# A change to a kernel

A Trainium2 kernel in raw Bass. Each change is traced through the code before it is run; then its result is given, and at the end why.

## The inputs

From the reference program:

~~~python
D_MODEL = 1024
BATCH = 1
SEQ = 1024
DEPTH = 1
GRID_W = 64
CTX_LEN = 256
D_MIX = D_MODEL
D_ATTN = D_MIX // 2
D_CONV = D_MIX - D_ATTN
HEAD_DIM = 64
N_HEADS = D_ATTN // HEAD_DIM
WIN_H = 8
WIN_W = 16
CONV_K = 3
ROPE_THETA = 10000.0
RMS_EPS = 1e-6
SPLIT_POINTS = (D_ATTN, 2 * D_ATTN, 3 * D_ATTN, 4 * D_ATTN,
                4 * D_ATTN + D_CONV, 4 * D_ATTN + 2 * D_CONV, 4 * D_ATTN + 3 * D_CONV)
D_IN = 4 * D_ATTN + 4 * D_CONV
MEM_LEN = 256
N_DIFF_HEADS = 4
DIFF_V_DIM = 2 * HEAD_DIM
N_FOX_HEADS = 8
N_MEM_HEADS = 4
MEM_HEAD_DIM = D_MODEL // N_MEM_HEADS
D_FF = 4 * D_MODEL
N_BUCKETS = 32
MAX_DISTANCE = 128
Q_BLOCK = 128
EPS = 1e-6
DIFF_QK_W = N_DIFF_HEADS * 2 * HEAD_DIM
DIFF_V_W = N_DIFF_HEADS * DIFF_V_DIM
FOX_W = N_FOX_HEADS * HEAD_DIM
IN_SPLITS = [DIFF_QK_W, DIFF_QK_W, DIFF_V_W, FOX_W, FOX_W, FOX_W, N_FOX_HEADS, D_MODEL, D_MODEL]
IN_COLS = int(sum(IN_SPLITS))
IN_OFFSETS = [int(v) for v in np.cumsum(IN_SPLITS)[:-1]]
def setup_inputs(seed=0):
    out = dict(first_inputs(seed))
    for name, value in second_inputs(seed + 1).items():
        if name != "x":
            out[name + "_2"] = value
    return out
def setup_inputs(seed=0):
    import zlib
    import numpy as np
    out = dict(_drawn_inputs(seed))
    spreads = {}
    factors = {'ctx': 3.772,
     'b_ada': 5.406,
     'q_norm_g': 8.0,
     'k_norm_g': 8.0,
     'rpb': 8.0,
     'conv_b': 8.0,
     'lambda_q1_2': 8.0,
     'lambda_k1_2': 3.299,
     'lambda_q2_2': 2.8,
     'g_subln_2': 7.045,
     'g_mix_2': 3.27,
     'g_mem_q_2': 8.0,
     'g_mem_kv_2': 8.0,
     'g_mlp_2': 8.674,
     'g_final_2': 8.732}
    for name, (base, spread) in spreads.items():
        noise = np.random.default_rng([zlib.crc32(name.encode()), seed]).standard_normal(out[name].shape)
        drawn = base * np.exp(spread * noise) if base else spread * noise
        out[name] = __import__('jax').numpy.asarray(drawn.astype(out[name].dtype))
    for name, factor in factors.items():
        out[name] = (out[name] * factor).astype(out[name].dtype)
    return out
~~~

## The kernel

This version passes the check below. Parts that the changes do not touch are left out, as marked.

~~~python
import math
from contextlib import ExitStack
import numpy as np
import concourse.bass as bass
from concourse import mybir
F = mybir.dt.float32
R = mybir.dt.float32r
ALU = mybir.AluOpType
ACT = mybir.ActivationFunctionType
AX = mybir.AxisListType
P = 128
D = 1024
T = 1024
C = 256
KT = D // P
NT = T // P
CT = C // P
BANK = 512
# ... lines 19 to 21 left out
NEG = -1.0e30
# ... lines 23 to 35 left out
FILL = {n: i for i, n in enumerate(
    ["x0", "ctx", "mix", "mem", "x1", "y", "merged", "x2", "memo", "x3"])}
NORM = {n: i for i, n in enumerate(["x0", "ctx", "mem", "x1", "x2", "x3", "final"])}
SCALED = {n: i for i, n in enumerate(["x0", "mem", "x1"])}
# ... lines 40 to 44 left out
CHUNKS = 8
V_NORM, V_MIXG, V_MEMQ, V_MEMKV, V_MLPG, V_FIN, V_BADA = 0, 8, 16, 24, 32, 40, 48
V_QG, V_KG, V_CW, V_CB, V_SUB, V_BF = 72, 73, 74, 86, 90, 91
V_SEL = V_BF + 8
V_COLS = V_SEL + 4
C_ID, C_TRI, C_ONE, C_BD = 0, 128, 256, 384
C_COLS = 512
# ... lines 52 to 55 left out
SEMS = """small_in ada_in0 ada_in1 ada_in2 ada_used ada_rows ada_turned x_in rows_in rope_in fl_in
raw_in0 raw_in1 w_hi w_split tile_done c_sig ada_step const_ready sq_ready
# ... lines 58 to 62 left out
half_done cv_step conv_done conv_out lin_evac xres_in0 xres_in1 spilled fl_proj fl_z fl_exp
fl_cum fl_out lam_step op_hi op_lo strip_in df_scores df_logits df_probs
df_inv df_comb df_pt df_pt_hi df_pt_lo df_pv df_osh df_out df_ms df_rstd df_normed df_ot df_done
# ... lines 66 to 72 stand in the diff
         "wv_done": ("fx_scores", 64), "u_copied": ("na_pt_lo", 64), "ev_read": ("fx_logits", 64),
         "a_turn": ("fx_probs", 64), "set_hi": ("fx_pt", 64), "set_lo": ("fx_pt_hi", 64),
# ... lines 75 to 81 stand in the diff
    with ctx:
        S = {n: ctx.enter_context(nc.semaphore(n)) for n in SEMS}
        S.update({n: S[old] for n, (old, _) in AGAIN.items()})
        LEFT = {n: left for n, (_, left) in AGAIN.items()}
        def alloc(stack, name, shape, dt=F):
            return stack.enter_context(nc.sbuf_tensor(name, shape, dt))
        vec = alloc(ctx, "vec", [P, V_COLS])
        con = alloc(ctx, "con", [P, C_COLS])
        mod = alloc(ctx, "mod", [P, 24, 2])
        gs = alloc(ctx, "gs", [P, KT, 2])
# ... lines 92 to 101 left out
        st = ExitStack()
# ... lines 103 to 105 left out
        act_hi = alloc(ctx, "act_hi", [P, KT, T], R)
        act_lo = alloc(ctx, "act_lo", [P, KT, T], R)
        res = alloc(ctx, "res", [P, KT, T])
        raw = alloc(ctx, "raw", [P, 2, KT, P])
        st = ExitStack()
# ... lines 111 to 113 left out
        w_hi = alloc(ctx, "w_hi", [P, 2, KT, P], R)
        w_lo = alloc(ctx, "w_lo", [P, 2, KT, P], R)
        stage = alloc(ctx, "stage", [P, 2, T])
        ps = ctx.enter_context(nc.psum_tensor("ps", [P, 8 * BANK], F))
        ident = con[:, C_ID:C_ID + P]
        tri = con[:, C_TRI:C_TRI + P]
        ones = con[:, C_ONE:C_ONE + P]
        bd64 = con[:, C_BD:C_BD + P]
        st1 = ExitStack()
        rs16 = alloc(st1, "rs16", [P, 2, NT])
        st = ExitStack()
        ada = alloc(st, "ada", [P, 4, KT, BANK])
        cond = alloc(st, "cond", [P, KT, 2])
        csig = alloc(st, "csig", [P, KT, 2])
        cond4 = alloc(st, "cond4", [P, KT, 4])
        zero = alloc(st, "zero", [P, P])
        mrow = alloc(st, "mrow", [P, 2, BANK])
        acc0b = alloc(st, "acc0b", [P, T])
        cstat = alloc(st, "cstat", [P, CT])
        st.close()
        st = ExitStack()
        gate_w = alloc(st, "gate_w", [P, 4, D])
        st.close()
        pt_hi = alloc(st1, "pt_hi", [P, PT_SLOTS, 2 * P], R)
        pt_lo = alloc(st1, "pt_lo", [P, PT_SLOTS, 2 * P], R)
        band_u1 = alloc(st1, "band_u1", [P, 14 * GRID_W])
        st = ExitStack()
        hc_hi = alloc(st, "hc_hi", [P, KT, C], R)
        hc_lo = alloc(st, "hc_lo", [P, KT, C], R)
        st.close()
        st = ExitStack()
        ctxT = alloc(st, "ctxT", [P, CT, D])
        st.close()
        st = ExitStack()
        cvr = alloc(st, "cvr", [P, 3, T])
        st.close()
        qp = alloc(st1, "qp", [P, 2, T], R)
        qr = alloc(st1, "qr", [P, 2, T], R)
        st = ExitStack()
# ... lines 153 to 155 left out
        kh = alloc(st1, "kh", [P, 2, T + C], R)
        kl = alloc(st1, "kl", [P, 2, T + C], R)
        vst = alloc(st1, "vst", [P, NT, 2, 2, HD], R)
        vct = alloc(st1, "vct", [P, CT, 2, 2, HD], R)
        band_u = [res[:, 3, 0:BAND_COLS], band_u1[:, 0:BAND_COLS]]
        rope_sb = alloc(st1, "rope_sb", [P, 2, T])
# ... lines 162 to 168 stand in the diff
        tA, tB, tC, tD = (res[:, j, :] for j in (4, 5, 6, 7))
        kraw, ksq, krs, vraw = (stage[:, 0, C * j:C * (j + 1)] for j in range(4))
# ... lines 171 to 174 left out
        qs = alloc(st4, "qs", [P, 2, T], R)
        va = alloc(st4, "va", [P, NT, 2, P], R)
        strip = alloc(st4, "strip", [P, T])
        pb = alloc(st4, "pb", [P, 2, T])
        p8_hi = alloc(st4, "p8_hi", [P, NT, 2 * P], R)
        p8_lo = alloc(st4, "p8_lo", [P, NT, 2 * P], R)
# ... lines 181 to 190 left out
        st = ExitStack()
        acc = alloc(st, "acc", [P, T])
        wfl = alloc(st, "wfl", [P, KT, 8])
        wfl_both = alloc(st, "wfl_both", [P, KT, 40], R)
# ... lines 195 to 201 left out
        w3 = alloc(st, "w3", [P, 3, 2, KT, P], R)
        st.close()
        dkh = alloc(st4, "dkh", [P, 2, T], R)
        dkl = alloc(st4, "dkl", [P, 2, T], R)
        st4.close()
        st = ExitStack()
        y_first = alloc(st, "y_first", [P, 2, T], R)
# ... lines 209 to 213 left out
        st = ExitStack()
# ... lines 215 to 224 left out
        st = ExitStack()
# ... lines 226 to 237 left out
        st = ExitStack()
# ... lines 239 to 260 left out
        SETS = [(X_HI[i][h], X_LO[i][h], X_WHOLE[i][h]) for i in range(7) for h in range(2)]
# ... lines 262 to 332 left out
        negc_dram = nc.dram_tensor("negc_dram", [8, T], F).ap()
# ... lines 334 to 337 left out
        NB = {"x0": (res, T, act_hi, act_lo, acc0b), "ctx": (ctxF, C, hc_hi, hc_lo, None),
# ... lines 339 to 364 left out
        def bank(b, c0=0, c1=BANK):
            return ps[:, b * BANK + c0:b * BANK + c1]
# ... lines 367 to 382 left out
        def pv_blocks(p):
            both = [(2 + j, 2 * p + j, 0, 2 * P) for j in range(2)]
            first = [(4, 2 * p - 1, 0, P)] if p > 0 else []
            second = [(4, 2 * p + 2, P, 2 * P)] if p < NT // 2 - 1 else []
            return both + first + second
# ... lines 388 to 394 left out
        MIX_HI = [[act_hi[:, k, 0:BANK], act_hi[:, k, BANK:T]] for k in range(KT)]
# ... lines 396 to 404 left out
        def fx_o(m):
            return bank(6, 2 * P * (m % 2), 2 * P * (m % 2) + 2 * P)
# ... lines 407 to 414 stand in the diff
        def _(sp):
            sp.dma_start(vec[:, :], small).then_inc(S["small_in"], 16)
            sp.dma_start(con[:, :], consts[:, 0:C_COLS]).then_inc(S["small_in"], 16)
# ... lines 418 to 421 left out
                sp.dma_start(raw[:, idx % 2, :, :], w_stream[idx].rearrange("p (k c) -> p k c", k=KT)
                             ).then_inc(S[f"raw_in{idx % 2}"], 16)
# ... lines 424 to 451 stand in the diff
            sp.wait_ge(S["ada_in1"], 32)
            sp.dma_start(gate_c, bcast(cond_dram, D)).then_inc(S["ada_in0"], 16)
# ... lines 454 to 472 left out
            def corner_kept(n):
                sp.wait_ge(S["a_sq"], 4 * n + 1)
                sp.dma_start(a_dram[n][:, 6, :], z22).then_inc(S["kept_22"], 16)
            def plain_kept(n):
                sp.wait_ge(S["a_sq"], 4 * n + (3 if n else 4))
                sp.dma_start(a_dram[n][:, 1:5:3, :], stage[:, :, 0:BANK]).then_inc(S["kept_z"], 16)
            def turned_kept(n):
                sp.wait_ge(S["a_turn"], LEFT["a_turn"] + 4 * n + 4)
                sp.dma_start(a_dram[n][:, 0:3:2, :], sq3[:, 1, :].rearrange("p (a c) -> p a c", a=2)
                             ).then_inc(S["kept_t"], 16)
                sp.dma_start(a_dram[n][:, 3, :], z12).then_inc(S["kept_t"], 16)
                sp.dma_start(a_dram[n][:, 5, :], turn4).then_inc(S["kept_t"], 16)
            def last_turned_kept():
                sp.wait_ge(S["a_turn"], LEFT["a_turn"] + 4 * PAIRS)
                sp.dma_start(a_dram[PAIRS - 1][:, 0:3:2, :], stage[:, :, BANK:T]).then_inc(S["kept_t"], 16)
                sp.dma_start(a_dram[PAIRS - 1][:, 3:6:2, :], stage[:, :, 0:BANK]).then_inc(S["kept_t"], 16)
            def set_load(q, j):
# ... lines 490 to 495 left out
                if j == 0:
                    sp.wait_ge(S["kept_22"], LEFT["kept_22"] + 16 * (2 * q + 2))
                    sp.wait_ge(S["kept_z"], 16 * (2 * q + 2))
                    sp.wait_ge(S["kept_t"], 48 * (2 * q + 2) if q < CHUNKS - 1 else 48 * PAIRS - 16)
# ... lines 500 to 541 left out
            for c in range(2):
                x = slice(c * BANK, (c + 1) * BANK)
                for k in range(len(POOL_ROWS[c]), KT):
# ... lines 545 to 551 stand in the diff
                if in_turn:
                    pool.wait_ge(S["w_split"], 2 * h + s)
                pool.wait_ge(S[f"raw_in{s}"], 16 * h + 16)
# ... lines 555 to 742 left out
        def _(act):
# ... lines 744 to 753 left out
            def norm_rms(name):
                r, w, b = NORM[name], NB[name][1], STAT_BANK[name]
                act.wait_ge(S["ss_ready"], r + 1)
                nc.scalar.activation(rt[:, 8 * (r % 2):8 * (r % 2) + w // P], bank(b, 0, w // P), ACT.Sqrt,
                                     bias=eps[:, 0:1], scale=1.0 / D).then_inc(S["rms_ready"], 1)
            def norm_hi(name, meanwhile={}, buf=stage):
                r, f = SCALED[name], FILL[name]
                w, hi = NB[name][1:3]
                for k in range(KT):
                    for other in meanwhile.get(k, []):
                        other()
                    act.wait_ge(S["scaled"], 8 * r + k + 1)
                    if shift(name, k) is None:
                        nc.scalar.activation(hi[:, k, :], buf[:, k % 2, 0:w], ACT.Copy
                                             ).then_inc(S["hi_ready"], 1)
                    else:
                        nc.scalar.activation(hi[:, k, :], buf[:, k % 2, 0:w], ACT.Identity,
                                             bias=shift(name, k)).then_inc(S["hi_ready"], 1)
            def gained_hi(name, k):
                nc.scalar.activation(act_hi[:, k, :], res[:, k, :], ACT.Copy, scale=gain(name, k)
                                     ).then_inc(S["hi_ready"], 1)
            act.wait_ge(S["small_in"], 48)
            nc.scalar.activation(csig[:, :, :], cond[:, :, :], ACT.Sigmoid).then_inc(S["c_sig"], 1)
# ... lines 777 to 786 stand in the diff
                nc.scalar.activation(act_lo_f[:, k, :], res[:, k, :], ACT.Square).then_inc(S["sq_ready"], 1)
            def cond_kept():
                act.wait_ge(S["c_sig"], 2)
                act.dma_start(cond_dram.rearrange("k p -> p k"), cond4[:, :, 0], allow_slow_non_contiguous=True
                              ).then_inc(S["ada_in1"], 16)
            for k in range(KT):
# ... lines 793 to 798 stand in the diff
                                     ).then_inc(S["sq_ready" if t == 0 else "ss_ready"], 8 if t == 0 else 1)
            def ctx_rms():
                act.wait_ge(S["sq_ready"], 16)
                act.wait_ge(S["ss_ready"], 2)
                nc.scalar.activation(rt[:, 8:8 + CT], cstat[:, :], ACT.Sqrt, bias=eps[:, 0:1], scale=1.0 / D
                                     ).then_inc(S["rms_ready"], 1)
            def ctx_gained(k):
# ... lines 806 to 813 stand in the diff
                act.wait_ge(S["ctx_scaled"], 13 + 4 * a)
                nc.scalar.activation(hc_hi[:, 4 * a:4 * a + 4, :], ctxF[:, 4 * a:4 * a + 4, :], ACT.Copy
# ... lines 816 to 819 left out
            def mix_pair(i, last_pair, first=False):
# ... lines 821 to 824 left out
                def head_rms(n):
                    act.wait_ge(S["qk_ss"], 2 * i + (n + 1))
                    nc.scalar.activation(hr[:, n, :], bank(2 * n, 0, 2 * NT), ACT.Sqrt, bias=eps[:, 0:1],
# ... lines 828 to 835 left out
                act.wait_ge(S["ada_in1"], 32)
# ... lines 837 to 848 left out
                nc.scalar.activation(krs, bank(6, C, 2 * C), ACT.Sqrt, bias=eps[:, 0:1],
# ... lines 850 to 881 left out
                def exp_unit(u):
# ... lines 883 to 885 left out
                    nc.scalar.activation(stage[:, u % 2, 0:w], stage[:, u % 2, 0:w], ACT.Exp,
                                         bias=nm[:, u % 2:u % 2 + 1], scale=-1.0,
# ... lines 888 to 1042 left out
            nc.scalar.activation(ef[:, :, :], ef[:, :, :], ACT.Ln, bias=one[:, 0:1]).then_inc(S["fl_exp"], 1)
# ... lines 1044 to 1073 left out
            def mix_pass(i, last_pass):
# ... lines 1075 to 1078 left out
                act.dma_start(strip[:, :], strip_t[bass.ds(i, 1)].rearrange("o p c -> (o p) c")
                              ).then_inc(S["strip_in"], 16)
# ... lines 1081 to 1112 left out
                def exp_map(u, m):
# ... lines 1114 to 1116 left out
                    nc.scalar.activation(buf[:, u % 2, 0:n], buf[:, u % 2, 0:n], ACT.Exp,
                                         bias=nm[:, c:c + 1], scale=-1.0,
# ... lines 1119 to 1160 left out
                for a in range(2):
                    row = negc_dram[bass.ds(2 * i + a, 1), :]
                    act.dma_start(nck[a], row.to_broadcast([P, T])).then_inc(S["fx_ck_in"], 16)
# ... lines 1164 to 1169 left out
                def exp_fox(u):
# ... lines 1171 to 1173 left out
                    nc.scalar.activation(stage[:, u % 2, 0:n], stage[:, u % 2, 0:n], ACT.Exp,
                                         bias=nm[:, u % 2:u % 2 + 1], scale=-1.0,
# ... lines 1176 to 1284 left out
            def q_half(h, src):
                n, c, x = h // 4, h // 2 % 2, slice((h % 2) * BANK, (h % 2 + 1) * BANK)
                if n >= 2:
                    act.wait_ge(S["mm_scores"], 8 * (n - 1))
# ... lines 1289 to 1296 left out
            def row_hi(k):
                act.wait_ge(S["mm_out"], 2 * (k // 2) + 2)
                act.wait_ge(S["tile_done"], T_MQ + 8)
                nc.scalar.activation(act_hi[:, k, :], res[:, k, :], ACT.Copy).then_inc(S["band_step"], 1)
            def half_out(g):
# ... lines 1302 to 1307 left out
                else:
                    act.wait_ge(S["tile_done"], T_MQ + 8)
                    nc.scalar.activation(act_hi[:, 6:8, x], src, ACT.Copy).then_inc(S["hi_ready"], 7 if g == 6 else 1)
# ... lines 1311 to 1413 left out
            def squared(n, c):
                z = ((z22, z11, z21, z12) if n else (z22, z11, z12, z21))[c]
                act.wait_ge(S["a_relu"], 4 * n + c + 1)
                nc.scalar.activation(z, z, ACT.Square).then_inc(S["a_sq"], 1)
            def set_high(q, j):
                hi, _, whole = SETS[7 * (q % 2) + j]
# ... lines 1420 to 1482 left out
            def final_rms(c):
                act.wait_ge(S["ss_ready"], r + 1 + c)
                nc.scalar.activation(rt[:, 8 * (r % 2) + 4 * c:8 * (r % 2) + 4 * c + 4], bank(6 + c, 0, 4), ACT.Sqrt,
                                     bias=eps[:, 0:1], scale=1.0 / D).then_inc(S["rms_ready"], 1)
            def wide(c):
                act.wait_ge(S["spread_again"], LEFT["spread_again"] + c + 1)
                nc.scalar.activation(wide_rstd[c], bank(6 + c), ACT.Copy).then_inc(S["rstd_wide"], 1)
            def pool_row_out(c, k):
                x = slice(c * BANK, (c + 1) * BANK)
                act.wait_ge(S["y_scaled"], LEFT["y_scaled"] + len(POOL_ROWS[0]) * c + POOL_ROWS[c].index(k) + 1)
                act.dma_start(y_t[:, k, x], res[:, k, x]).then_inc(S["y_out"], 16)
# ... lines 1494 to 1512 left out
        def _(dve):
# ... lines 1514 to 1535 left out
            def norm_scale(name, buf=stage, meanwhile={}):
                src, w, hi, lo, _ = NB[name]
# ... lines 1538 to 1563 left out
            nc.vector.memset(eps[:, :], EPS).then_inc(S["const_ready"], 1)
            nc.vector.memset(one[:, :], 1.0)
            nc.vector.memset(zero[:, :], 0.0).then_inc(S["const_ready"], 1)
            dve.wait_ge(S["small_in"], 48)
            nc.vector.tensor_scalar(out=qg8[:, :], in0=vec[:, V_QG:V_QG + 1], scalar1=0.125, scalar2=None,
                                    op0=ALU.mult).then_inc(S["const_ready"], 1)
            nc.vector.tensor_scalar(out=subg[:, :], in0=vec[:, V_SUB:V_SUB + 1], scalar1=1.0 - LAMBDA_INIT,
                                    scalar2=None, op0=ALU.mult).then_inc(S["const_ready"], 1)
            nc.vector.memset(cond4[:, :, 2:4], 0.0)
# ... lines 1573 to 1589 stand in the diff
                if k >= 2:
                    dve.wait_ge(S["lo_ready"], k - 1)
                nc.vector.scalar_tensor_tensor(out=stage[:, k % 2, :], in0=res[:, k, :], scalar=gain("x0", k),
                                               in1=ps[:, 6 * BANK:8 * BANK], op0=ALU.mult, op1=ALU.mult
                                               ).then_inc(S["scaled"], 1)
            def x_low(k):
                dve.wait_ge(S["hi_ready"], k + 1)
                nc.vector.scalar_tensor_tensor(out=act_lo[:, k, :], in0=stage[:, k % 2, :], scalar=shift("x0", k),
                                               in1=act_hi[:, k, :].bitcast(F), op0=ALU.add, op1=ALU.subtract
# ... lines 1599 to 1602 left out
            for k in range(2, KT):
                accumulate("x0", k, act_lo_f[:, k, :])
            dve.drain().then_inc(S["acc_done"], 8)
# ... lines 1606 to 1613 stand in the diff
                x_low(k)
                x_low(k + 1)
# ... lines 1616 to 1619 left out
            def ctx_normed():
                dve.wait_ge(S["rows_in"], 32)
                dve.wait_ge(S["rstd_spread"], NORM["ctx"] + 1)
                rstd = bank(STAT_BANK["ctx"], 0, C).rearrange("p (o t) -> p o t", o=1).to_broadcast([P, 4, C])
# ... lines 1624 to 1631 left out
            def gate_sum(m):
                dve.wait_ge(S["ada_in0"], 16 * 10)
                nc.vector.tensor_tensor_reduce(out=GATE_W[m], in0=GATE_W[m], in1=gate_c, scale=1.0,
                                               scalar=vec[:, V_BADA + 16 + m:V_BADA + 17 + m], op0=ALU.mult,
                                               op1=ALU.add, accum_out=mod[:, 16 + m, 0:1]).then_inc(S["ada_step"], 1)
            def mixed_lo(k, src=None):
                dve.wait_ge(S["hi_ready"], 8 * FILL["mix"] + OUT_ROWS.index(k) + 1)
                nc.vector.tensor_tensor(act_lo[:, k, :], res[:, k, :] if src is None else src,
                                        act_hi[:, k, :].bitcast(F), ALU.subtract).then_inc(S["lo_ready"], 1)
            def mix_pair(i, last_pair, gates={}):
                def head_rstd(n, sq):
# ... lines 1643 to 1645 left out
                    nc.vector.tensor_copy(sq.rearrange("p (t d) -> p t d", d=HD),
                                          hr[:, n, :].rearrange("p (t o) -> p t o", o=1)
                                          .to_broadcast([P, 2 * NT, HD])).then_inc(S["qk_rstd"], 1)
# ... lines 1649 to 1720 left out
                def logits(u):
                    a, qt = divmod(u, NT)
                    _, nl, col0 = window(qt)
# ... lines 1724 to 1820 left out
                for a in range(2):
                    nc.vector.tensor_copy(rb[:, :, a, :], rs16[:, a, :].rearrange("p (t o) -> p t o", o=1)
                                          .to_broadcast([P, NT, HD])).then_inc(S["na_tail"], 1)
# ... lines 1824 to 1838 left out
            mix_pair(0, False, {"keys": [0, 1, 2], "spread": [3, 4, 5], 2: [6], 7: [7]})
# ... lines 1840 to 1846 left out
            nc.vector.tensor_tensor(cv_y, cv_x, cv_y, ALU.mult).then_inc(S["conv_done"], 1)
            mixed_lo(7, cv_y)
# ... lines 1849 to 1855 stand in the diff
                dve.wait_ge(S["acc_done"], 2 * i + (8 * r + s))
                ac = NB[norm][4]
                nc.vector.tensor_tensor(ac[:, :], ac[:, :], SQUARES[norm][:, s, :], ALU.add
                                        ).then_inc(S["acc_done"], 1)
            def residual_tile(name, T0, gated, s, i):
# ... lines 1861 to 1865 left out
                if gated:
                    gate = mod[:, bass.ds(16 + 2 * i + s, 1), 0:1].rearrange("p a b -> p (a b)")
# ... lines 1868 to 1877 left out
            def gained_lo(name, k):
                dve.wait_ge(S["hi_ready"], 8 * FILL[name] + k + 1)
                nc.vector.scalar_tensor_tensor(out=act_lo[:, k, :], in0=res[:, k, :], scalar=gain(name, k),
                                               in1=act_hi[:, k, :].bitcast(F), op0=ALU.mult, op1=ALU.subtract
# ... lines 1882 to 1927 left out
            both = bank(2, 0, 40 * NT).rearrange("p (t h) -> p t h", h=40)
            nc.vector.tensor_tensor(zf[:, :, :], both[:, :, 0:8],
                                    vec[:, V_BF:V_BF + 8].rearrange("p (o h) -> p o h", o=1)
                                    .to_broadcast([P, NT, 8]), ALU.add).then_inc(S["fl_z"], 1)
            dve.wait_ge(S["fl_z"], 3)
            nc.vector.tensor_tensor(zf[:, :, :], both[:, :, 32:40], zf[:, :, :], ALU.add).then_inc(S["fl_z"], 1)
# ... lines 1934 to 1978 left out
            def mix_pass(i, last_pass):
# ... lines 1980 to 2001 left out
                dve.wait_ge(S["strip_in"], 16 * i + 32)
# ... lines 2003 to 2052 left out
                def blocks_normed(b0, b1, n, half):
# ... lines 2054 to 2056 left out
                    nc.vector.tensor_tensor(o2[:, b0:b1, :], o2[:, b0:b1, :],
                                            ms8[:, b0:b1].rearrange("p (t o) -> p t o", o=1)
                                            .to_broadcast([P, b1 - b0, P]), ALU.mult).then_inc(S["df_normed"], 1)
# ... lines 2060 to 2119 left out
                for a in range(2):
                    nc.vector.tensor_copy(frb[:, :, a, :], rsf[:, a, :].rearrange("p (t o) -> p t o", o=1)
                                          .to_broadcast([P, NT, HD])).then_inc(S["fx_tail"], 1)
# ... lines 2123 to 2172 left out
            def row_logits(u):
                dve.wait_ge(S["mm_scores"], u + 1 if u < 24 else u + 2 - u % 2)
# ... lines 2175 to 2269 left out
            def evacuate(n, step):
# ... lines 2271 to 2284 left out
                elif step == 3:
                    dve.wait_ge(S["wv_done"], done(n, 4))
                    dve.wait_ge(S["kept_z"], 16 * n)
                    nc.vector.scalar_tensor_tensor(out=z11, in0=bank(b0), scalar=0.0, in1=sp3[:, 0:BANK], op0=ALU.max,
                                                   op1=ALU.mult).then_inc(S["a_relu"], 1)
# ... lines 2290 to 2292 left out
                else:
                    dve.wait_ge(S["wv_done"], done(n, 6))
                    dve.wait_ge(S["kept_t"], 48 * n)
                    nc.vector.tensor_tensor(z12, u_sum, bank(b0 + 3), ALU.subtract).then_inc(S["ev_read"], 1)
            def relu(n, out, z, ready):
                c = BANK if out is z12 or out is z22 else 0
                dve.wait_ge(S["ev_read"], LEFT["ev_read"] + ready)
                nc.vector.scalar_tensor_tensor(out=out, in0=z, scalar=0.0, in1=sp3[:, c:c + BANK], op0=ALU.max,
                                               op1=ALU.mult).then_inc(S["a_relu"], 1)
            def turned(n):
                dve.wait_ge(S["a_sq"], 4 * n + 4)
# ... lines 2304 to 2309 left out
            def last_turned(step):
                n, a = PAIRS - 1, LEFT["a_turn"] + 4 * (PAIRS - 1)
                if step == 0:
                    dve.wait_ge(S["a_sq"], 4 * n + 4)
# ... lines 2314 to 2318 left out
                else:
                    dve.wait_ge(S["kept_z"], 16 * PAIRS)
# ... lines 2321 to 2406 left out
            for m in range(4 * CHUNKS):
# ... lines 2408 to 2417 left out
                if m == 2:
                    dve.wait_ge(S["kept_t"], 48 * (PAIRS - 1))
# ... lines 2420 to 2487 left out
            def final_scale(c, k):
                x = slice(c * BANK, (c + 1) * BANK)
                nc.vector.scalar_tensor_tensor(out=res[:, k, x], in0=res[:, k, x], scalar=gain("final", k),
                                               in1=bank(4 + c), op0=ALU.mult, op1=ALU.mult).then_inc(S["y_ready"], 1)
# ... lines 2492 to 2505 left out
        def _(pe):
            def mm3(out, wh, wl, xh, xl, start, stop, onto=False):
                nc.tensor.matmul(out, wh, xh, start=start, stop=False, skip_group_check=onto)
                nc.tensor.matmul(out, wh, xl, start=False, stop=False, skip_group_check=onto)
                return nc.tensor.matmul(out, wl, xh, start=False, stop=stop, skip_group_check=onto)
# ... lines 2511 to 2528 left out
            def project_half(s, b0, c):
                x = slice(c * BANK, (c + 1) * BANK)
                for k in range(KT):
                    last = mm3(bank(b0 + c), w_hi[:, s, k, :], w_lo[:, s, k, :], act_hi[:, k, x], act_lo[:, k, x],
# ... lines 2533 to 2543 left out
            def spread(name):
                w, r, b = NB[name][1], NORM[name], STAT_BANK[name]
                pe.wait_ge(S["rstd_ready"], r + 1)
                for t in range(w // P):
                    j = 8 * (r % 2) + t
                    last = nc.tensor.transpose(ps[:, b * BANK + t * P:b * BANK + (t + 1) * P],
                                               rt[:, j:j + 1].to_broadcast([P, P]), ident)
                last.then_inc(S["rstd_spread"], 1)
            def cleared(b):
# ... lines 2553 to 2572 stand in the diff
            for b in (0, 1, 5):
# ... lines 2574 to 2585 stand in the diff
                                   k == KT - 1)
# ... lines 2587 to 2608 stand in the diff
            def context_keys(i, s=0):
                pe.wait_ge(S["hc_in"], 32 * i + 32)
                return project(s, 6, hc_hi, hc_lo, C, ready=filled("ctx"))
# ... lines 2612 to 2619 left out
            def neighbourhood(i, last_pair, first=False):
# ... lines 2621 to 2627 left out
                def head_spread(n, sq, b0):
                    pe.wait_ge(S["qk_rstd"], 4 * i + (2 * n + 2))
                    for t in range(NT):
                        last = nc.tensor.transpose(ps[:, b0 * BANK + t * P:b0 * BANK + (t + 1) * P],
                                                   sq[:, t * P:(t + 1) * P], ident)
# ... lines 2633 to 2685 left out
                def scores(u):
                    a, qt = divmod(u, NT)
                    key0, nl, _ = window(qt)
# ... lines 2689 to 2765 left out
            def linear_pair(name, T0, operand, i, ready=None, last=False):
                L = LINEAR[name]
                hi, lo = (MIX_HI, MIX_LO) if name == "out" else (act_hi, act_lo)
                for s in range(2):
                    tile_ready(2 * i + (T0 + s))
                    pe.wait_ge(S["lin_evac"], 2 * i + (10 * L + s + 1))
                    if last and s == 1:
                        project(s, 2 * s, act_hi, act_lo, T, range(0, 4), whole=False).then_inc(S["act_read"], 1)
                        project(s, 2 * s, act_hi, act_lo, T, range(4, 8), first=False).then_inc(S["tile_done"], 1)
# ... lines 2775 to 2820 left out
            def forget(k):
                filled("x1")(k)
                for c in range(2):
                    x = slice(c * BANK, (c + 1) * BANK)
                    if k == KT - 1:
                        nc.tensor.matmul(ps[0:8, x], wfl_both[:, k, 0:8], act_lo[:, k, x], start=False, stop=False,
                                         skip_group_check=True)
# ... lines 2828 to 2867 left out
            rows = logf[:, :, :].rearrange("p t h -> p (t h)")
# ... lines 2869 to 2887 left out
            def mix_pass(i, last_pass):
                t0 = 10 * i + T_MIX
                ob = 10 * i + 1
                def turned(base, c):
# ... lines 2892 to 3075 left out
            for c in range(2):
# ... lines 3077 to 3079 left out
                else:
                    project(c, 2 * c, act_hi, act_lo, T).then_inc(S["tile_done"], 1)
# ... lines 3082 to 3095 left out
            def scores(u):
# ... lines 3097 to 3111 left out
                last.then_inc(S["mm_scores"], 1)
# ... lines 3113 to 3167 left out
            def product(n, i, ks, x_hi, x_lo, ready=None):
# ... lines 3169 to 3172 left out
                for k in ks:
# ... lines 3174 to 3176 left out
                    nc.tensor.matmul(out, hi[:, w], x_hi(k), start=(not onto and k == 0), stop=False,
                                     skip_group_check=onto)
# ... lines 3179 to 3183 left out
                for k in ks:
                    w = slice(k * P, (k + 1) * P)
                    last = nc.tensor.matmul(out, lo[:, w], x_hi(k), start=False, stop=(k == ks[-1]),
                                            skip_group_check=onto)
# ... lines 3188 to 3216 left out
            def output_product(m, i):
# ... lines 3218 to 3224 left out
                hi, lo, _ = SETS[7 * (q % 2) + i]
# ... lines 3226 to 3234 left out
            def final_spread(c, b, sent):
                r = NORM["final"]
                for t in range(4):
                    j = 8 * (r % 2) + 4 * c + t
                    last = nc.tensor.matmul(bank(b, t * P, (t + 1) * P), rt[:, j:j + 1].to_broadcast([P, P]), ident,
                                            start=True, stop=True)
                last.then_inc(S[sent], 1)
            def keep_busy(n):
                hi, _, _ = SETS[7 * ((CHUNKS - 1) % 2) + 6]
                w = w_slot(W_HI, PAIRS + 4 * CHUNKS - 1, 6)
                for _ in range(n):
# ... lines 3246 to 3256 left out
            final_spread(0, 6, "spread_again")
# ... lines 3258 to 3260 left out
            final_spread(1, 7, "spread_again")
def _tiles(w, cols=P):
    n = w.shape[1] // cols
    return w.reshape(KT, P, n, cols).transpose(2, 1, 0, 3).reshape(n, P, KT * cols)
def _cols(v):
    return v.reshape(-1, P).T
def _feature_major(a):
# ... lines 3268 to 3274 stand in the diff
    ones = np.ones((P, P))
    bd = np.kron(np.eye(2), np.ones((HD, HD)))
    return np.concatenate([ident, tri, ones, bd], 1).astype(np.float32)
# ... lines 3278 to 3288 left out
def _by_columns(x):
    return x.reshape(GRID_H, GRID_W, -1).transpose(1, 0, 2).reshape(T, -1)
# ... lines 3291 to 3294 left out
def _place_rpb(rpb):
    near = np.concatenate([rpb, np.full((8, 15, 1), NEG, rpb.dtype)], 2)
    near = np.concatenate([near, np.full((8, 1, 32), NEG, rpb.dtype)], 1)
    cq, r = (v.reshape(-1, 1) for v in np.divmod(np.arange(P), GRID_H))
    first = np.clip(r - 4, 0, GRID_H - 8)
    def placed(n_cols, shift, inside):
        ck, rk = (v.reshape(1, -1) for v in np.divmod(np.arange(n_cols * GRID_H), GRID_H))
# ... lines 3302 to 3306 left out
def _place_rel(rel_bias):
    rows = np.full((4, T + P - 1), NEG, rel_bias.dtype)
    rows[:, :T] = rel_bias[_buckets(T)[::-1]].T
    return rows[:, np.arange(P - 1, -1, -1)[:, None] + np.arange(T)]
_OUT = "out_0_dram"
def kernel(**inputs):
# ... lines 3313 to 3349 left out
    ins = dict(x_t=x_t, ctx_t=ctx_t, ctx_r=ctx_r, mem_t=mem_t, cond_t=cond_t, small=small, lam4=lam4,
               consts=_constants(), rope=_rope(),
               band_t=_place_rpb(a["rpb"][0]), strip_t=_place_rel(a["rel_bias_2"]), w_fl=w_fl,
               w_ada=_modulation(a["w_ada"][0]),
# ... lines 3354 to 3366 left out
~~~

## The check

Each version is built for the chip and then run in the instruction-level simulator with its race detector on. The run must end, and the outputs must be finite and agree with the reference within bounds. A version can fail by a data race, a semaphore race, a deadlock, NaN or inf, wrong values, a read of memory that it has not written, or a refusal by the build. The simulator fills memory that was never written with NaN and refuses most reads of bytes that still belong to an earlier tile.

## Change 1, to the kernel above

~~~diff
--- before.py
+++ after.py
@@ -66,7 +66,7 @@
 fx_ck_in fx_bias_m fx_scores fx_cmax fx_logits fx_probs fx_pt fx_pt_hi fx_pt_lo
 fx_pv fx_osh fx_out fx_tail fx_ot fx_done gate_copied gate_out0 gate_out1 mg_sig mg_step mq_split_hi
 mq_split_lo kv_hi kv_lo kv_out kv_in x_rest mm_scores mm_max mm_probs mm_norm mm_pt mm_pt_hi mm_pt_lo mm_pv mm_out rstd_copied act_read
-a_relu a_sq kept_z kept_t x_next y_ready y_out
+a_relu a_sq kept_z kept_t x_next y_ready ada_next
 issued""".split()
 AGAIN = {"xw_sum": ("na_scores", 64), "xw_hi": ("na_cmax", 64), "xw_lo": ("na_logits", 64),
          "wv_sum": ("na_probs", 64), "wv_hi": ("na_pt", 64), "wv_lo": ("na_pt_hi", 64),
@@ -75,7 +75,7 @@
          "set_in0": ("fx_pt_lo", 64), "set_in1": ("df_scores", 64), "set_in2": ("df_logits", 64),
          "set_in3": ("df_probs", 64), "wv_late": ("mm_pt_hi", 32), "kept_22": ("mm_norm", 64), "set_in4": ("fx_bias_m", 64), "set_in5": ("na_pv", 32), "xw_half": ("lam_step", 4),
          "rstd_wide": ("mm_pt", 32), "y_scaled": ("mm_probs", 32),
-         "spread_again": ("mm_scores", 32), "set_in6": ("x_next", 16)}
+         "spread_again": ("mm_scores", 32), "set_in6": ("x_next", 16), "y_out": ("ada_next", 16)}
 def program(nc, x_t, ctx_t, ctx_r, mem_t, cond_t, small, lam4, consts, rope, band_t, strip_t,
             w_fl, w_ada, w_gate, w_stream, y_t):
     ctx = ExitStack()
@@ -162,7 +162,8 @@
         st1.close()
         ADA_SLOT = [ada[:, 1], ada[:, 2], ada[:, 0], ada[:, 3]]
         ADA_OUT = [0, 1, 5, 5]
-        ADA_IN = ["ada_in0", "ada_in1", "ada_in2", "strip_in"]
+        ADA_PART = [(0, 0, 1), (0, 1, 1), (1, 0, 2), (2, 0, 2), (3, 0, 2)]
+        ADA_IN = ["ada_in0", "ada_next", "ada_in1", "ada_in2", "strip_in"]
         gate_c = res[:, 0, :]
         GATE_W = [gate_w2[:, 0], gate_w2[:, 1], gate_w[:, 3], gate_w[:, 2], gate_w[:, 1], gate_w[:, 0],
                   res[:, 1, :], res[:, 2, :]]
@@ -407,8 +408,11 @@
         FOX_STEPS = {False: [2, 2, 3, 1, 3, 1, 3, 1, 2, 2, 3, 1, 3, 1, 0, 0],
                      True: [1, 1, 2, 0, 2, 0, 3, 1, 2, 1, 2, 1, 2, 2, 4, 4]}
         FOX_GATE = {False: {1: 4, 5: 5, 9: 6, 13: 7}, True: {3: 4, 8: 5, 13: 6, 15: 7}}
-        def turned_rows(n, m):
-            i = 8 * (m // 2) + 2 * n + m % 2
+        def ada_columns(n):
+            _, r, rows = ADA_PART[n]
+            return slice(2 * P * r, 2 * P * (r + rows))
+        def turned_rows(row, a):
+            i = 8 * a + row
             return bank(4, 4 * i, 4 * i + 4)
         block = ctx.enter_context(nc.Block())
         @block.sync
@@ -424,28 +428,31 @@
             def gate_load(m):
                 sp.dma_start(GATE_W[m], w_gate[m]).then_inc(S["ada_in0"], 16)
             def ada_load(n):
-                sp.dma_start(ADA_SLOT[n], w_ada[n].rearrange("p (k c) -> p k c", k=KT)).then_inc(S[ADA_IN[n]], 16)
+                c, x = ADA_PART[n][0], ada_columns(n)
+                sp.dma_start(ADA_SLOT[c][:, :, x], w_ada[c].rearrange("p (k c) -> p k c", k=KT)[:, :, x]
+                             ).then_inc(S[ADA_IN[n]], 16)
             sp.dma_start(res[:, 0:2, :], x_t[:, 0:2, :]).then_inc(S["x_in"], 16)
             sp.dma_start(res[:, 2:4, :], x_t[:, 2:4, :]).then_inc(S["x_next"], 16)
             sp.dma_start(res[:, 4:6, :], x_t[:, 4:6, :]).then_inc(S["kv_in"], 16)
             sp.dma_start(res[:, 6:8, :], x_t[:, 6:8, :]).then_inc(S["x_rest"], 16)
             tile_load(0)
             ada_load(0)
+            ada_load(1)
             tile_load(1)
-            ada_load(1)
             ada_load(2)
             ada_load(3)
-            sp.wait_ge(S["ada_used"], 1)
+            ada_load(4)
+            sp.wait_ge(S["ada_used"], 2)
             sp.dma_start(ctxT[:, :, :], ctx_r).then_inc(S["rows_in"], 16)
             sp.wait_ge(S["rows_in"], 16)
-            sp.wait_ge(S["ada_used"], 2)
+            sp.wait_ge(S["ada_used"], 3)
             sp.dma_start(ctxF[:, :, :], ctx_t).then_inc(S["rows_in"], 16)
             tile_load(2)
             tile_load(3)
-            sp.wait_ge(S["ada_used"], 3)
+            sp.wait_ge(S["ada_used"], 4)
             for m in range(2, 6):
                 gate_load(m)
-            sp.wait_ge(S["ada_used"], 4)
+            sp.wait_ge(S["ada_used"], 5)
             for m in range(2):
                 gate_load(m)
             sp.wait_ge(S["scaled"], 3)
@@ -545,7 +552,7 @@
                     ready += 1
                     sp.wait_ge(S["y_ready"], ready)
                     sp.dma_start(y_t[:, k, x], res[:, k, x]).then_inc(S["y_out"], 16)
-            sp.wait_ge(S["y_out"], 32 * KT)
+            sp.wait_ge(S["y_out"], LEFT["y_out"] + 32 * KT)
         @block.gpsimd
         def _(pool):
             def split(h, s, free=True, in_turn=False):
@@ -777,10 +784,11 @@
             act.wait_ge(S["const_ready"], 1)
             nc.scalar.activation(rsum[:, 0:1], eps[:, :], ACT.Sqrt)
             def ada_row(n):
+                c, x = ADA_PART[n][0], ada_columns(n)
                 act.wait_ge(S["ada_used"], n + 1)
-                if n >= 2:
+                if n >= 3:
                     act.wait_ge(S["ada_turned"], n - 1)
-                nc.scalar.activation(mrow[:, n % 2, :], bank(ADA_OUT[n]), ACT.Copy
+                nc.scalar.activation(mrow[:, c % 2, x], bank(ADA_OUT[c], x.start, x.stop), ACT.Copy
                                      ).then_inc(S["ada_rows"], 1)
             def x0_square(k):
                 act.wait_ge(S[("x_in", "x_next", "kv_in", "x_rest")[k // 2]], 16)
@@ -793,6 +801,7 @@
                 x0_square(k)
             norm_rms("x0")
             ada_row(0)
+            ada_row(1)
             def ctx_square(t):
                 act.wait_ge(S["rows_in"], 16)
                 nc.scalar.activation(ctxT[:, t, :], ctxT[:, t, :], ACT.Square, accum_out=cstat[:, t:t + 1]
@@ -806,8 +815,8 @@
                 act.wait_ge(S["ctx_scaled"], 1 if k < 4 else 9)
                 nc.scalar.activation(ctxF[:, k, :], ctxF[:, k, :], ACT.Identity, bias=shift("ctx", k),
                                      scale=gain("ctx", k)).then_inc(S["ctx_scaled"], 1)
-            norm_hi("x0", {2: [lambda: ada_row(1), cond_kept], 4: [lambda: ada_row(2)],
-                           6: [lambda: ada_row(3), lambda: ctx_square(0), lambda: ctx_square(1), ctx_rms]})
+            norm_hi("x0", {2: [lambda: ada_row(2), cond_kept], 4: [lambda: ada_row(3)],
+                           6: [lambda: ada_row(4), lambda: ctx_square(0), lambda: ctx_square(1), ctx_rms]})
             for k in range(KT):
                 ctx_gained(k)
             for a in range(2):
@@ -1573,17 +1582,19 @@
             dve.wait_ge(S["c_sig"], 1)
             nc.vector.tensor_tensor(cond4[:, :, 0:2], cond[:, :, :], csig[:, :, :], ALU.mult).then_inc(S["c_sig"], 1)
             def modulation(n):
-                k = slice(2 * n, 2 * n + 2)
+                c, r, rows = ADA_PART[n]
+                k0 = 2 * c + r
+                k = slice(k0, k0 + rows)
                 both = mod[:, 0:16, :].rearrange("p (a k) c -> p a k c", a=2)[:, :, k, :]
-                rows = bank(4, 0, 64).rearrange("p (a k c) -> p a k c", a=2, c=4)[:, :, k, 0:2]
+                turned = bank(4, 0, 64).rearrange("p (a k c) -> p a k c", a=2, c=4)[:, :, k, 0:2]
                 bias = (vec[:, V_BADA:V_BADA + 16].rearrange("p (a k o) -> p a k o", a=2, o=1)[:, :, k, :]
-                        .to_broadcast([P, 2, 2, 2]))
+                        .to_broadcast([P, 2, rows, 2]))
                 dve.wait_ge(S["ada_turned"], n + 1)
-                nc.vector.tensor_tensor(both, rows, bias, ALU.add).then_inc(S["ada_step"], 1)
+                nc.vector.tensor_tensor(both, turned, bias, ALU.add).then_inc(S["ada_step"], 1)
                 dve.wait_ge(S["ada_step"], 2 * n + 1)
-                nc.vector.scalar_tensor_tensor(out=gs[:, k, :], in0=mod[:, 8 + 2 * n:10 + 2 * n, :], scalar=1.0,
+                nc.vector.scalar_tensor_tensor(out=gs[:, k, :], in0=mod[:, 8 + k0:8 + k0 + rows, :], scalar=1.0,
                                                in1=vec[:, V_NORM:V_NORM + 8].rearrange("p (m o) -> p m o", o=1)[:, k, :]
-                                               .to_broadcast([P, 2, 2]), op0=ALU.add, op1=ALU.mult
+                                               .to_broadcast([P, rows, 2]), op0=ALU.add, op1=ALU.mult
                                                ).then_inc(S["ada_step"], 1)
                 dve.wait_ge(S["ada_step"], 2 * n + 2)
             def x_scaled(k):
@@ -1606,8 +1617,10 @@
             norm_rstd("x0")
             dve.wait_ge(S["rstd_spread"], 1)
             for k in range(0, KT, 2):
-                modulation(k // 2)
+                modulation(k // 2 + (k > 0))
                 x_scaled(k)
+                if k == 0:
+                    modulation(1)
                 x_scaled(k + 1)
                 if k == 6:
                     norm_rstd("ctx")
@@ -1849,7 +1862,7 @@
             mixed_lo(3)
             nc.vector.memset(acc[:, :], 0.0)
             dve.drain()
-            dve.wait_ge(S["ada_step"], 16)
+            dve.wait_ge(S["ada_step"], 18)
             def add_square(name, norm, s, i):
                 r = NORM[norm]
                 dve.wait_ge(S["sq_ready"], 2 * i + (8 * r + s + 1))
@@ -2553,20 +2566,24 @@
                 nc.tensor.matmul(bank(b), zero[:, :], con[:, 0:BANK], start=True, stop=True)
             def ada_plain(n):
                 pe.wait_ge(S[ADA_IN[n]], 16)
+                c, x = ADA_PART[n][0], ada_columns(n)
                 for k in range(KT):
                     j = 32 * (k % 4)
-                    last = nc.tensor.matmul(ps[j:j + 4, ADA_OUT[n] * BANK:(ADA_OUT[n] + 1) * BANK], cond4[:, k, :],
-                                            ADA_SLOT[n][:, k, :], start=False, stop=(k >= 4), skip_group_check=True,
-                                            tile_position=(0, j))
+                    last = nc.tensor.matmul(ps[j:j + 4, ADA_OUT[c] * BANK + x.start:ADA_OUT[c] * BANK + x.stop],
+                                            cond4[:, k, :], ADA_SLOT[c][:, k, x], start=False, stop=(k >= 4),
+                                            skip_group_check=True, tile_position=(0, j))
                 last.then_inc(S["ada_used"], 1)
             def clock_kept(n):
                 for _ in range(n):
                     nc.tensor.matmul(bank(3), ident, con[:, 0:BANK], start=True, stop=True)
             def turn_rows(n):
                 pe.wait_ge(S["ada_rows"], n + 1)
-                for m in range(4):
-                    last = nc.tensor.matmul(turned_rows(n, m), mrow[:, n % 2, m * P:(m + 1) * P],
-                                            vec[:, V_SEL:V_SEL + 4], start=True, stop=True)
+                c, r0, rows = ADA_PART[n]
+                for r in range(r0, r0 + rows):
+                    for a in range(2):
+                        last = nc.tensor.matmul(turned_rows(2 * c + r, a),
+                                                mrow[:, c % 2, (2 * r + a) * P:(2 * r + a + 1) * P],
+                                                vec[:, V_SEL:V_SEL + 4], start=True, stop=True)
                 last.then_inc(S["ada_turned"], 1)
             pe.wait_ge(S["small_in"], 48)
             pe.wait_ge(S["const_ready"], 2)
@@ -2574,12 +2591,13 @@
                 cleared(b)
             clock_kept(12)
             sum_squares("x0")
-            spread("x0")
             pe.wait_ge(S["c_sig"], 2)
             ada_plain(0)
+            spread("x0")
             turn_rows(0)
+            ada_plain(1)
+            turn_rows(1)
             clock_kept(2)
-            ada_plain(1)
             def first_rows(s, ks):
                 for k in ks:
                     last = project(s, 2 - 2 * s, act_hi, act_lo, T, [k], filled("x0") if s == 0 else None, k == 0,
@@ -2587,22 +2605,23 @@
                 return last
             tile_ready(T_ATT)
             first_rows(0, [0])
-            turn_rows(1)
+            ada_plain(2)
             tile_ready(T_ATT + 1)
             first_rows(1, [0])
-            ada_plain(2)
+            turn_rows(2)
             first_rows(0, [1])
-            turn_rows(2)
+            ada_plain(3)
             first_rows(1, [1])
+            turn_rows(3)
+            first_rows(0, [2])
             cleared(ADA_OUT[3])
-            ada_plain(3)
-            first_rows(0, [2])
-            turn_rows(3)
+            ada_plain(4)
             first_rows(1, [2])
+            turn_rows(4)
             first_rows(0, [3])
             first_rows(1, [3])
             first_rows(0, range(4, 6))
-            pe.wait_ge(S["ada_step"], 8)
+            pe.wait_ge(S["ada_step"], 10)
             spread("ctx")
             first_rows(0, range(6, KT)).then_inc(S["tile_done"], 1)
             first_rows(1, range(4, KT)).then_inc(S["half_done"], 2)
@@ -3268,7 +3287,7 @@
     return np.ascontiguousarray(a.T.reshape(KT, P, -1).transpose(1, 0, 2))
 def _modulation(w):
     w = w[:, :2 * D].reshape(KT, P, 2, 4, 2, P)
-    return w.transpose(3, 1, 0, 2, 4, 5).reshape(4, P, -1)
+    return w.transpose(3, 1, 0, 4, 2, 5).reshape(4, P, -1)
 def _constants():
     ident = np.eye(P)
     tri = np.triu(np.ones((P, P)))
~~~

### Trace

1. Hunks in order.
 - SEMS: `y_out` leaves, `ada_next` enters. AGAIN makes `y_out` an alias of `ada_next` with 16 left.
 - `ADA_PART` gives five parts over four chunks, and `ADA_IN` has five names.
 - `ada_columns` and `turned_rows(row, a)` replace `turned_rows(n, m)`; `turned_rows` addresses bank 4.
 - SP: `ada_load` by part, five loads, `ada_used` thresholds 2, 3, 4, 5.
 - Final `y_out` wait gains `LEFT["y_out"]`.
 - ACT: `ada_row` by part on `mrow`, banks 0, 1, 5; the calls are renumbered.
 - DVE: `modulation` by part; `modulation(1)` sits between `x_scaled(0)` and `x_scaled(1)`; the `ada_step` wait becomes 18.
 - PE: `ada_plain` and `turn_rows` by part; the issue order among `first_rows` is changed; the `ada_step` wait becomes 10.
 - Host: `_modulation` transposes columns to (r, a, p).

2. `ada_next` and `y_out`. Does an increment reach the wrong wait? Part 1's load adds 16 and `ada_plain(1)` waits 16. The output DMAs come at the end, 16 of them at 16 each, which is 256 = 32 * KT. The final wait is 16 + 256 = 272. `S.update` runs after the SEMS dictionary is built, so the alias resolves. The count closes.

3. Other load semaphores. Part 2 now uses `ada_in1`; `cond_kept` adds another 16 to it. `cond_kept` follows `ada_row(2)` on ACT, which waits `ada_used` 3, and that increment follows `ada_plain(2)`'s wait on `ada_in1`. The wait of 16 therefore precedes the second increment. Gate loads on `ada_in0` come after `ada_used` 4 or 5, well after `ada_plain(0)`. Part 4 keeps `strip_in`, one increment of 16 as before.

4. Overwrite of the `ada` slots. Chunk 0 is finished at `ada_used` 2, chunk 1 at 3, chunk 2 at 4, chunk 3 at 5. SP's thresholds name exactly those values, in the former chunk order.

5. Column layout. The new host order puts column r*256 + a*128 + p. `ada_columns` for (0,1,1) is 256:512; `turn_rows` takes `mrow[:, c % 2, (2r+a)*P : ...]` and sends it to i = 8a + 2c + r. The old i was 8*(m//2) + 2n + m%2 with m = 2a + r, the same place. In `modulation`, part 1 has k0 = 1 and reads slice 1:2 with `rows` = 1; part 4 has k0 = 6 and slice 6:8. Shapes [P, 2, rows, 2] agree. Values would be right if every access were ordered.

6. `mrow` reuse. Part 3 (chunk 2) writes slot 0 and waits `ada_turned` 2, so parts 0 and 1 are turned. Part 4 writes slot 1 and waits `ada_turned` 3, so part 2 is turned. Parts 0 and 1 share slot 0 at disjoint columns. Closed by `if n >= 3`.

7. Bank 0 shared by parts 0 and 1. Does `ada_plain(1)` write bank 0 while ACT reads it for part 0? PE issues `ada_plain(0)`, `spread("x0")`, `turn_rows(0)`, `ada_plain(1)`. `turn_rows(0)` waits `ada_rows` 1, posted by `ada_row(0)` on completion. Ordered. `turn_rows(1)` then waits `ada_rows` 2, so part 1's read of bank 0 also ends before anything later on PE.

8. Bank 1, part 2. `ADA_OUT[1]` is 1, so `ada_plain(2)` writes bank 1 and posts `ada_used` 3. ACT's `ada_row(2)` then copies `bank(ADA_OUT[c], x.start, x.stop)`, that is bank 1 columns 0:512 on all partitions, and posts `ada_rows` 3. What does PE do in between? The new lines are
 `ada_plain(2)` / `tile_ready(T_ATT + 1)` / `first_rows(1, [0])` / `turn_rows(2)`.
 `first_rows(1, ...)` calls `project(s, 2 - 2 * s, act_hi, act_lo, T, ...)` with s = 1, so its base is bank 0, and T = 1024 columns fill banks 0 and 1 of 512 each. With [k] = [0] the `k == 0` argument opens the group, so bank 1 is overwritten.

9. Does a wait close step 8? `turn_rows(2)` is the only PE instruction that waits `ada_rows` 3, and it stands after `first_rows(1, [0])`. In the old code `turn_rows(1)`, which waited for the chunk-1 copy, stood before `tile_ready(T_ATT + 1)`. `filled("x0")` is passed only `if s == 0 else None`, so it guards nothing here. The earlier `first_rows(0, [0])` at most waits for row 0 of x0, and ACT's `ada_row(2)` comes at k = 2 of `norm_hi`, after rows 0 and 1. `tile_ready` concerns the weight tile, whose body is left out; the printed pool waits name `raw_in` and `w_split`, not `ada_rows`. No printed line orders the copy before the matmuls.

10. Timing of step 8. The end of `ada_plain(2)` releases ACT's copy and lets PE go straight on to bank 0 and bank 1. The Trainium skill's PSUM page says TensorE writing and ScalarE reading one bank and quadrant at once is a `PSUM_COLLISION`, and here they touch the same bytes as well. If PE wins, the copied modulation rows are projection sums. Both are consequences of one unordered pair.

11. Bank 4. `modulation(0)` on DVE waits `ada_turned` 1 and reads bank 4. PE's `turn_rows(1)` writes bank 4 after waiting only `ada_rows` 2, and `ada_row(1)` waits only `ada_used` 2. Nothing sends DVE's read back to PE first; formerly `turn_rows(1)` stood behind `first_rows(0, [0])`, whose `filled("x0")` row 0 came from DVE after `modulation(0)`. The columns are disjoint, but the bank and quadrants are the same. This is a second unordered pair, less likely to overlap, since eight matmuls and a copy lie between. Later turns are safe: `ada_row(3)` runs after `scaled` 4, which follows `modulation(2)`.

12. Bank 5. `turn_rows(3)` waits `ada_rows` 4, the copy of chunk 2, before `cleared(ADA_OUT[3])` and `ada_plain(4)`. Ordered.

13. Deadlock. `modulation(1)` needs `turn_rows(1)`, which precedes every `first_rows`. `ada_row(2)` needs `scaled` 2, then `ada_used` 3; `ada_plain(2)` needs only `first_rows(0, [0])`. `turn_rows(3)` and `(4)` need `scaled` 4 and 6, which need parts 2 and 3 turned, and those are earlier on PE. No cycle. `ada_step` totals 10 and, with eight gate sums, 18.

14. Weighing. Numbers, layout and semaphore counts agree, and no cycle appears. The bank 1 pair of steps 8 and 9 is unordered on every schedule and overlaps in bytes; the bank 4 pair supports the same kind. Wrong values would only follow from it. The forecast is a data race between the projection's write of bank 1 and `ada_row(2)`'s read.

Verdict before the run: it fails with a data race (chance of passing: 4 in 100).

### Result

The version failed with a data race.

~~~text
PsumBankConflict: PSUM bank conflict (core 0): PE WRITE(ps) and the earlier DVE READ(ps) both use PSUM bank 4, partitions 0-31, and nothing orders them: the earlier instruction is DVE instruction #16 and engine PE is only synchronized with DVE instructions through #15.
Prior Instruction I-5849 : DVE TensorTensor wait:S[ada_turned]>=1 out=[dt.float32@mod_set:[[48, 128], [16, 2], [1, 2]]] in=[dt.float32@ps_set+2048:[[4096, 128], [32, 2], [1, 2]], dt.float32@vec_set+48:[[103, 128], [8, 2], [0, 2]]] op=AluOpType.add  update:S[ada_step]++1
Current Instruction I-9900 :  PE Matmult wait:S[ada_rows]>=2 out=[dt.float32@ps_set+2052:[[4096, 128], [1, 4]]] in=[dt.float32@vec_set+99:[[103, 128], [1, 4]], dt.float32@mrow_set+256:[[1024, 128], [1, 128]]] start_tensor_calc=True stop_tensor_calc=True tile_size=(128, 128) tile_position=(0, 0) 
~~~

## Trying a fix

Step 11 found it: DVE #16 is `modulation(0)`'s read of bank 4, and the PE matmul waiting `ada_rows` 2 is `turn_rows(1)`. PE must wait for that read's `ada_step` 1. Steps 8 and 9's bank 1 pair needs `turn_rows(2)` before `first_rows(1, [0])`.

~~~diff
--- before.py
+++ after.py
@@ -2597,4 +2597,5 @@
             turn_rows(0)
             ada_plain(1)
+            pe.wait_ge(S["ada_step"], 1)
             turn_rows(1)
             clock_kept(2)
@@ -2607,7 +2608,7 @@
             first_rows(0, [0])
             ada_plain(2)
+            turn_rows(2)
             tile_ready(T_ATT + 1)
             first_rows(1, [0])
-            turn_rows(2)
             first_rows(0, [1])
             ada_plain(3)
~~~

The read itself posts `ada_step` 1, and DVE waits for that value before its next increment, so the new wait has no semaphore race. `modulation(0)` needs only `turn_rows(0)` and `spread("x0")`, both earlier on PE. The moved `turn_rows(2)` needs `scaled` 2 and `ada_used` 3, both reachable, and puts the bank 1 copy before the projection. No count changes. The remaining risk is a conflict in a left-out line. Chance of passing: 88 in 100.

The patched version passed the check.

The run confirms that the patched order passes, though it was not run on a chip. The `ada_step` wait cures the reported pair. The `turn_rows(2)` move was not tested alone; it makes PE wait for the bank 1 copy before `first_rows(1, [0])`. The wait could also stand on ACT before `ada_row(1)`. "Needs only `turn_rows(0)` and `spread("x0")`" is too narrow: DVE also waits `small_in` 48 and `c_sig` 1 before `modulation(0)`.

## Why change 1 failed

The Trainium skill's PSUM page gives the rule: a TensorE write and a VectorE access of one bank and quadrant at once raise `PSUM_COLLISION`, disjoint columns included. A chip would be harmed if the two overlap; whether they do was not tested on one. Before the change a second guard stood beside the one of step 11: the old `ada_row(1)` ran at k = 2 of `norm_hi`, after `scaled` 2, and the old `turn_rows(1)` waited for its copy.

The trace in hindsight. The forecast of a data race was right, but step 14 put another pair first: "a data race between the projection's write of bank 1 and `ada_row(2)`'s read". The reported pair is the one that step 11 had found exactly and ranked second. Its PE write, `turn_rows(1)`, stands earlier on PE than `first_rows(1, [0])`.

The bank 1 pair is likely real, but no message names it. Step 9 rests partly on `tile_ready`, whose body is left out, so step 14's "unordered on every schedule" claims more than the printed lines show. The patched version orders that pair as well, so its pass does not show whether the wait on `ada_step` alone would have been enough.

The failing run confirms step 11's finding that no order leads from DVE's read to PE. Its guess that the two are less likely to overlap is not tested. The pass bears out the counts of steps 2 and 13: 272 for `y_out`, 10 and 18 for `ada_step`. Step 13's "`ada_plain(2)` needs only `first_rows(0, [0])`" leaves out its own wait for the load, 16 on `ada_in1`.

To carry over. When one step is split into parts and a later part's copy is moved earlier, check which engine's wait used to stand between a read of a shared PSUM bank and PE's next write to it, even at disjoint columns.
